# A change to a kernel

A Trainium2 kernel in raw Bass. Each change is traced through the code before it is run; then its result is given, and at the end why.

## The inputs

From the reference program:

~~~python
D_MODEL = 2048
BATCH = 1
SEQ = 256
DEPTH = 1
PLE_DIM = 256
A_HEADS = 16
A_KV_GROUPS = 4
A_REP = A_HEADS // A_KV_GROUPS
HEAD_DIM = 64
A_WIDTH = A_HEADS * HEAD_DIM
A_KV_WIDTH = A_KV_GROUPS * HEAD_DIM
CMP_LEN = 32
CMP_STRIDE = 16
CMP_RATIO = CMP_LEN // CMP_STRIDE
SEL_BLOCK = 64
SEL_TOP_N = 16
WINDOW = 512
Q_BLOCK = 128
FORCE_BONUS = 1000.0
B_WIDTH = D_MODEL // 2
B_GROUPS = 8
B_GROUP_DIM = B_WIDTH // B_GROUPS
B_CHUNK = 128
N_BRANCHES = 2
NEG = -1e30
EPS = 1e-6
IN_SPLITS = [A_WIDTH,
             6 * A_KV_WIDTH,
             3 * A_HEADS,
             A_WIDTH,
             2 * B_WIDTH,
             B_WIDTH,
             N_BRANCHES * D_MODEL]
IN_WIDTH = int(sum(IN_SPLITS))
SPLIT_IDX = [int(c) for c in np.cumsum(IN_SPLITS)[:-1]]
DEPTH_2 = 2
N_META = 16
GRID_W = 64
EPS_2 = 1e-5
N_EVEN = (DEPTH_2 + 1) // 2
N_ODD = DEPTH_2 // 2
SSD_HEAD_DIM = 64
SSD_WIDTH = D_MODEL
SSD_HEADS = SSD_WIDTH // SSD_HEAD_DIM
SSD_GROUPS = 8
SSD_STATE = 128
def setup_inputs(seed=0):
    out = dict(first_inputs(seed))
    for name, value in second_inputs(seed + 1).items():
        if name != "x":
            out[name + "_2"] = value
    return out
def setup_inputs(seed=0):
    import zlib
    import numpy as np
    out = dict(_drawn_inputs(seed))
    spreads = {}
    factors = {'cmp_pe_k': 8.0,
     'cmp_w1_k': 3.673,
     'cmp_w2_k': 3.627,
     'cmp_pe_v': 5.703,
     'ln_v_g': 7.526,
     'ln_v_b': 8.0,
     'sgu_b': 4.974,
     'e_norm_g_2': 3.155,
     'e_conv_b_2': 3.18,
     'e_ssd_norm_g_2': 4.87,
     'e_dw_b_2': 7.323,
     'e_ln_g_2': 8.0,
     'e_ln_b_2': 8.0,
     'o_norm_g_2': 8.0,
     'o_rpb_2': 8.0,
     'final_norm_g_2': 22.166,
     'e_D_2': 37.911}
    for name, (base, spread) in spreads.items():
        noise = np.random.default_rng([zlib.crc32(name.encode()), seed]).standard_normal(out[name].shape)
        drawn = base * np.exp(spread * noise) if base else spread * noise
        out[name] = __import__('jax').numpy.asarray(drawn.astype(out[name].dtype))
    for name, factor in factors.items():
        out[name] = (out[name] * factor).astype(out[name].dtype)
    return out
~~~

## The kernel

This version passes the check below. Parts that the changes do not touch are left out, as marked.

~~~python
from contextlib import ExitStack
import concourse.bass as bass
from concourse import mybir
F = mybir.dt.float32
R = mybir.dt.float32r
ALU = mybir.AluOpType
ACT = mybir.ActivationFunctionType
AX = mybir.AxisListType
ds = bass.ds
P = 128
D = 2048
DT = D // P
S1 = 256
META = 16
T2 = S1 + META
HD = 64
NEG = -1e30
UNITS = 32
HEADS, GROUPS = 16, 4
CMP_LEN, CMP_STRIDE = 32, 16
# ... lines 21 to 23 left out
BW = 1024
BG = 8
EPS1 = 1e-6
SH, SG, SN = 32, 8, 128
K5, K31 = 5, 31
EPS2 = 1e-5
GRID = 64
KH, KWIN = 4, 16
# ... lines 32 to 39 left out
E_GG = E_GV + D
(R_FINAL, R_ENORM, R_SSD, R_ONORM, R_LNG, R_LNB, R_DWB, R_LNV) = range(8)
R_DW = 8
R_CW = R_DW + K31
R_CB = R_CW + 2 * K5
R_META = R_CB + 2
NROW = R_META + META
# ... lines 47 to 53 stand in the diff
            ("gv", 4, 16, 8), ("dt", 0, 1, 1), ("gg", 4, 16, 8), ("xs", 4, 16, 8), ("bc", 4, 16, 8),
            ("zb2", 4, 16, 8), ("z2", 4, 16, 8), ("oa", 4, 16, 8), ("ob", 4, 16, 8),
            ("v", 4, 16, 8), ("kq", 8, 32, 16), ("z3", 4, 16, 8), ("o3", 4, 16, 8)]
class Stream:
    def __init__(self, name, its, chunks, pairs, c0, p0):
        self.name, self.its, self.chunks, self.pairs, self.c0, self.p0 = name, its, chunks, pairs, c0, p0
        self.end = c0 + chunks
        self.ppi = pairs // its if its else pairs
ST = {}
_c = _p = 0
for _n, _i, _k, _q in _STREAMS:
    ST[_n] = Stream(_n, _i, _k, _q, _c, _p)
# ... lines 66 to 96 left out
class Steps:
    def __init__(self, eng, sem):
        self.eng, self.sem, self.n = eng, sem, 0
    def do(self, ins):
        ins.then_inc(self.sem, 1)
        self.n += 1
    def sync(self, back=0):
        self.eng.wait_ge(self.sem, self.n - back)
def build(nc, A, out):
    with ExitStack() as ctx:
        def sb(name, shape, dt=F):
            return ctx.enter_context(nc.sbuf_tensor(name, shape, dt))
        sems = {}
        def S(name):
            if name not in sems:
                sems[name] = ctx.enter_context(nc.semaphore(name))
            return sems[name]
# ... lines 114 to 116 left out
        MH = sb("op_hi", [P, DT, T2], R)
        ML = sb("op_lo", [P, DT, T2], R)
        RES = sb("residual", [P, DT, T2])
        PC = sb("param_cols", [P, DT, NROW])
        ident = sb("ident", [P, P])
        ones = sb("ones", [P, P])
        fold = {"gate": sb("fold_gate", [P, 48]), "dt": sb("fold_dt", [P, 64])}
        triF = sb("tri_f", [P, P])
        triB = sb("tri_b", [P, P])
        rstd = sb("rstd", [P, T2])
        ms = sb("ms", [P, T2])
        slopes = sb("slopes", [P, HEADS])
        nslopes = sb("nslopes", [P, HEADS])
# ... lines 130 to 135 stand in the diff
        def ar(off, *dims):
            n = 1
            for d in dims:
                n *= d
            assert off + n <= AN, (off, dims)
            v = arena[:, off:off + n]
            if len(dims) == 1:
                return v
            names = "abcd"[:len(dims)]
            kw = {names[i]: dims[i] for i in range(len(dims))}
            return v.rearrange(f"p ({' '.join(names)}) -> p {' '.join(names)}", **kw)
# ... lines 147 to 154 stand in the diff
        PR = ar(11392, D)
        qkvT = ar(0, 20, S1)
# ... lines 157 to 160 left out
        def a_bank(U, h):
            qb, branch = U % 4 // 2, U % 2
            n = P * (qb + 1)
            return ps[:, 1 + 2 * h if qb else 4 + h, n * branch:n * branch + n]
        DM = ar(19860, 384)
        OA = ar(11392, 8, S1)
        LP = CMP_LEN // 2
# ... lines 168 to 173 stand in the diff
        Pc = ar(15424, 2, HEADS, NC)
        PcT = ar(10880, 2, 2, P)
# ... lines 176 to 197 left out
        GA = ar(2048, 16, S1)
# ... lines 199 to 209 left out
        PH, PL = MH[:, 6:8, 0:S1], ML[:, 6:8, 0:S1]
# ... lines 211 to 242 left out
        KT = ar(0, DT, T2 + META)
# ... lines 244 to 254 left out
        def both(b, step, lo, n, o=slice(0, P)):
# ... lines 256 to 262 left out
        MV = ar(14848, DT, P)
# ... lines 264 to 266 left out
        tab_dram = nc.dram_tensor("rpb_table", [SH, 7, P], F, kind="Internal").ap()
        bias_dram = nc.dram_tensor("bias_by_column", [4, 16, SH * 7, 32], F, kind="Internal").ap()
        cum_dram = nc.dram_tensor("cum_rows", [2 * SH, T2], F, kind="Internal").ap()
# ... lines 270 to 287 left out
        hi8 = [r[:, :].rearrange("p (t n) -> p t n", t=8) for r in whi]
        lo8 = [r[:, :].rearrange("p (t n) -> p t n", t=8) for r in wlo]
        landed = [S(f"chunk_landed_{i}") for i in range(RING)]
        hi_ready, half_done = S("hi_ready"), S("half_done")
        lo_sem = {"dve": S("lo_dve"), "pool": S("lo_pool")}
        acc_free = S("acc_free")
        src_ready, mh_ready, ml_ready = S("src_ready"), S("mh_ready"), S("ml_ready")
# ... lines 295 to 314 left out
        def lo_wait(eng, c, n):
            who, count = LO[2 * c + n]
            eng.wait_ge(lo_sem[who], count)
# ... lines 318 to 327 left out
        def load_stream(sp_eng, name, between=None):
            s = ST[name]
            w, col, row = SRC[name]
            per = s.chunks // s.pairs
            for i in range(s.chunks):
                r = row + 8 * (i % per)
                at = col + 256 * (i // per)
                load_chunk(sp_eng, s, i, wide[(s.c0 + i) % RING], w[:, r:r + 8, at:at + 256])
                if between is not None:
                    between(i)
        def split_hi(act, c, n):
            if c >= CHUNKS:
                return
            if n == 0:
                act.wait_ge(landed[c % RING], 16 * (c // RING + 1))
            if c >= 2:
                same = KIND[c] == KIND[c - 2]
                act.wait_ge(half_done, 2 * c + n - 3 if same else 2 * c - 2)
            nc.scalar.activation(hi_view(c, n), half_view(raw[c % RING], c, n), ACT.Copy).then_inc(hi_ready, 1)
# ... lines 347 to 361 left out
        def stream_side(eng, kind, name, evac=None, extra=None, pre=None):
# ... lines 363 to 406 left out
        def stream_pe(pe, name, NT=S1, off=0, tile0=0, need=None, lo=0, hi=None):
            s = ST[name]
            for i in range(lo, s.chunks if hi is None else hi):
                for n in range(2):
                    multiply(pe, s, i, n, NT, off, tile0, need)
        def narrow(pe, name, n, NT):
# ... lines 413 to 415 left out
            for h in range(2):
                lo_wait(pe, c, h)
# ... lines 418 to 421 left out
            mm.then_inc(half_done, 2)
        def pairof(par):
            return slice(2 * par, 2 * par + 2)
        def split_op_act(act, name, src, hi, per, free_at=0, only=None):
            g0, n = SPL[name]
            if free_at:
                act.wait_ge(half_done, 2 * free_at)
            for g in range(n) if only is None else [only]:
                act.wait_ge(src_ready, g0 + g + 1)
                nc.scalar.activation(hi(g), src(g), ACT.Copy).then_inc(mh_ready, 1)
        def split_op_dve(dve, name, src, hi, lo, g):
# ... lines 433 to 442 stand in the diff
        NORM = {n: i for i, n in enumerate(["cf"])}
        sq_done, sq_used, sq_total = S("sq_done"), S("sq_used"), S("sq_total")
        def hi_scaled(act, name, src, row, g, free_at):
            g0, _ = SPL[name]
            act.wait_ge(half_done, 2 * free_at)
# ... lines 448 to 451 left out
            ins.then_inc(mh_ready, 1)
        def lo_scaled(dve, name, src, row, g):
            g0, _ = SPL[name]
            dve.wait_ge(mh_ready, g0 + g + 1)
            for t in range(4 * g, 4 * g + 4):
                x = src(t)
                NT = x.shape[-1]
                ins = nc.vector.scalar_tensor_tensor(out=ML[:, t, 0:NT], in0=x, scalar=PC[:, t, row:row + 1],
                                                     in1=MH[:, t, 0:NT].bitcast(F), op0=ALU.mult, op1=ALU.subtract)
            ins.then_inc(ml_ready, 1)
        def square_pair(act, e, j, src):
# ... lines 463 to 465 left out
            nc.scalar.activation(SQ_PSUM if (e, j) == (0, 0) else o, src, ACT.Square).then_inc(sq_done, 1)
# ... lines 467 to 473 left out
        def total_pe(pe, e, bank, NT):
            pe.wait_ge(sq_used, 7 * e + 7)
            for k in range(2):
                mm = nc.tensor.matmul(ps[:, bank, 0:NT], ones[:, :], SQZ[:, 0, k, 0:NT], start=(k == 0), stop=(k == 1))
            mm.then_inc(sq_total, 1)
        block = ctx.enter_context(nc.Block())
# ... lines 480 to 489 stand in the diff
                       W_in[:, :, C_GATE:C_ZA])
            for n in ("kvw", "zuz", "merge"):
                load_stream(sp_eng, n)
            s = ST["ple"]
            for i in range(2):
                load_chunk(sp_eng, s, i, raw[(s.c0 + i) % RING][:, :].rearrange("p (t n) -> p t n", t=2),
# ... lines 496 to 503 left out
            sp_eng.wait_ge(S("cum_rows_ready"), 2)
            for d in range(2):
                nc.sync.dma_start(cum_dram[d * SH:(d + 1) * SH, :], CF[0:SH, d, :]).then_inc(S("cum_stored"), 16)
            sp_eng.wait_ge(S("cum_stored"), 32)
            sp_eng.wait_ge(S("tri_free"), 1)
            def load_rows(G, hp):
                if G > 0:
                    sp_eng.wait_ge(S("seg_exp"), 4 * G - 2 + 2 * hp)
                src = bass.AP(cum_dram.tensor, G * (4 * T2) + hp * 2 * T2,
                              [[0, P], [SH * T2, 2], [T2, 2], [1, T2]])
                nc.sync.dma_start(ROWS[:, hp], src).then_inc(S(f"rows_landed_{hp}"), 16)
# ... lines 515 to 524 left out
            def load_bias(H):
                sp_eng.wait_ge(S("bias_used"), max(0, 2 * (H // 2) - 4) + SEED)
                for t in range(4):
                    src = bass.AP(bias_dram.tensor, (t * 16 * SH + H) * 7 * 32 + (KH - 1) * 32,
# ... lines 529 to 547 left out
            for part in range(2):
                for tt in (1, 0):
                    cols = slice(512 * part, 512 if part == 0 else D)
# ... lines 551 to 554 left out
        def _(pool):
            g = Steps(pool, S("pool_step"))
            def side(name):
                stream_side(pool, "pool", name)
# ... lines 559 to 582 left out
            def load_w1(j):
                nm = "kv"[j]
                landed = S(f"w1_landed_{nm}")
# ... lines 586 to 602 stand in the diff
            g.do(nc.gpsimd.iota(dmi[:, 0:P], pattern=[[-1, P]], base=0, channel_multiplier=1))
            g.do(nc.gpsimd.iota(dmi[:, P:384], pattern=[[-1, S1]], base=P, channel_multiplier=1))
# ... lines 605 to 607 left out
            g.do(nc.gpsimd.affine_select(out=MC, in_=MC, compare_op=ALU.is_ge, fill=0.0, base=-(CMP_LEN - 1),
# ... lines 609 to 629 left out
            for h in range(HEADS):
                r = NC * (h % 8)
                nc.gpsimd.dma_start(VCB[h // 8][r:r + NC, (h % 8) * HD:(h % 8 + 1) * HD],
                                    VCN[0:NC, (h // 4) * HD:(h // 4 + 1) * HD]).then_inc(S("vcb_landed"), 16)
            side("qb")
# ... lines 635 to 643 stand in the diff
            for n in ("upa", "upb", "out1", "pgate", "gv"):
                side(n)
            pool.wait_ge(ml_ready, sum(SPL["merged"]))
# ... lines 647 to 698 left out
            for t in range(4):
                for half in range(2):
                    n = SH * 7 // 2
                    src = bass.AP(tab_dram.tensor, half * n * P + GRID - 1 + WIN0[t] - 16 * t, [[P, n], [-1, 16], [1, 32]])
# ... lines 703 to 723 left out
            g.do(nc.gpsimd.affine_select(out=m[:, 16:64], in_=m[:, 16:64], compare_op=ALU.is_ge, fill=NEG,
                                         base=7 - 16, pattern=[[-1, 48]], channel_multiplier=1))
            g.sync()
            for t in range(4):
                for r in range(KH):
                    o = HD * (t % 2)
                    nc.gpsimd.dma_start(MQ[o + r:o + HD:KH, t // 2, :], MW[16 * t:16 * t + 16, WIN0[t]:WIN0[t] + 32]).then_inc(S("mask_spread"), 16)
# ... lines 731 to 740 left out
        def _(act):
            a = Steps(act, S("act_step"))
            def side(name, evac=None, **kw):
                stream_side(act, "act", name, evac, **kw)
# ... lines 745 to 749 left out
            def copy_to(dst, fn, NT, scale=1.0):
                def evac(j, par):
                    nc.scalar.activation(tiles(dst, j), ps[:, pairof(par), 0:NT], fn,
                                         scale=scale).then_inc(acc_free, 1)
                return evac
# ... lines 755 to 819 stand in the diff
            act.wait_ge(half_done, 2 * ST["gate"].end)
            g_ = GT[0:6 * HEADS, :]
            nc.scalar.activation(g_, ps[0:6 * HEADS, 2 * (ST["gate"].p0 % 2), 0:S1], ACT.Copy).then_inc(acc_free, 1)
            act.wait_ge(S("cmp_shifted"), 1)
            nc.scalar.activation(Pc, Pc, ACT.Exp).then_inc(S("cmp_exp"), 1)
            def kvw_extra(i):
# ... lines 826 to 829 left out
                if i == 2:
                    act.wait_ge(S("cmp_psum"), CMP_PSUM["pct"])
                    nc.scalar.activation(PcT[0:120], ps[0:120, 6, :].rearrange("p (a b n) -> p a b n", a=2, b=2),
                                         ACT.Copy).then_inc(S("pct_ready"), 1)
            side("kvw", copy_to(qkvT[:, 16:20], ACT.Copy, S1), extra=kvw_extra)
            zu = ST["zuz"]
            def zuz_to(j):
# ... lines 837 to 839 left out
                nc.scalar.activation(dst, ps[:, 2 * ((zu.p0 + j) % 2), :].rearrange("p (a n) -> p a n", a=2), ACT.Copy).then_inc(acc_free, 1)
            def attn_exp(U):
                b, n = U % 2, P * (U % 4 // 2 + 1)
                act.wait_ge(S("a_negmax"), U + 1)
                for h in range(2):
                    ins = nc.scalar.activation(SOb[:, b, h, 0:n], SOb[:, b, h, 0:n], ACT.Exp, bias=small[:, 2 * b + h:2 * b + h + 1],
                                               accum_out=small[:, 8 + 2 * b + h:9 + 2 * b + h])
                ins.then_inc(S("a_exp"), 1)
            def attn_pt(U):
# ... lines 849 to 851 left out
                qb = U % 4 // 2
# ... lines 853 to 1064 left out
                def evac(par):
                    dst = ZB2.rearrange("p (h i) n -> p i h n", h=2)[:, ds(G + 0, 1)].rearrange("p a h n -> p (a h) n")
                    nc.scalar.activation(dst, ps[:, pairof(par), 0:T2], ACT.Copy).then_inc(acc_free, 1)
                return evac
            for pr in range(2 * SG):
                G = pr // 2
# ... lines 1071 to 1159 left out
            def vo_copies(tq, part):
                cols = slice(512 * tq, 512 * tq + 512)
# ... lines 1162 to 1185 left out
            def soft_exp(U):
                b = U % 2
                act.wait_ge(S("n_negmax"), U + 1)
                for e in range(2):
                    ins = nc.scalar.activation(SO[b][:, AT[e]:AT[e] + NW], SO[b][:, AT[e]:AT[e] + NW], ACT.Exp, bias=small[:, 16 + 2 * b + e:17 + 2 * b + e],
                                               accum_out=small[:, 20 + 2 * b + e:21 + 2 * b + e])
# ... lines 1192 to 1224 left out
            def out_squares(j):
                act.wait_ge(S("out_psum"), j + 1)
                for tt in range(2):
                    ins = nc.scalar.activation(SQO[:, j % 2, tt], ps[:, 4 + j % 4, S1 * tt:S1 * tt + S1], ACT.Square,
                                               accum_out=small[:, 32 + 8 * tt + j:33 + 8 * tt + j])
# ... lines 1230 to 1233 left out
            act.wait_ge(S("factor_ms"), 7)
            nc.scalar.activation(small[:, 50:52], small[:, 48:50], ACT.Sqrt).then_inc(S("factor_rt"), 1)
            act.wait_ge(S("out_factor"), 1)
            for part in range(2):
# ... lines 1238 to 1240 left out
                nc.scalar.activation(o, o, ACT.Copy, scale=small[:, 52:53]).then_inc(S("out_by_act"), 1)
        @block.vector
        def _(dve):
            v = Steps(dve, S("dve_step"))
            V = nc.vector
            def side(name, evac=None, **kw):
                stream_side(dve, "dve", name, evac, **kw)
# ... lines 1248 to 1250 left out
            def tl(j, base=0):
                return slice(base + 2 * j, base + 2 * j + 2)
            v.do(V.memset(small[:, :], 0.0))
# ... lines 1254 to 1314 stand in the diff
                        dve.wait_ge(S("pc_psum"), k + 1)
                        V.tensor_copy(PC[:, 4 * k:4 * k + 4, :],
                                      ps[:, 4 + k, 0:4 * NROW].rearrange("p (a n) -> p a n", a=4)).then_inc(S("pc_ready"), 1)
# ... lines 1318 to 1324 stand in the diff
                    for b in range(2):
                        win = bass.AP(src.tensor, src.offset + b, [src.ap[0], [CMP_STRIDE, NC], [2, LP]])
# ... lines 1327 to 1344 stand in the diff
                o = slice(HD * e, HD * e + HD)
                ins = V.tensor_copy(KBD[o, :, e, :], ps[o, 5, 0:HID].rearrange("p (g n) -> p g n", g=GROUPS))
            ins.then_inc(S("kcd_ready"), 1)
            side("kvs")
# ... lines 1349 to 1358 left out
            V.tensor_tensor(Pc3, Pc3, cmx.unsqueeze(2).to_broadcast([P, 32, NC]), ALU.subtract).then_inc(S("cmp_shifted"), 1)
            def swap_halves(br, t):
                src = qkvT[:, 12 + 4 * br + t, :]
                V.tensor_copy(KX[0:HD, 2 * br + t, :], src[HD:P])
                V.tensor_copy(KX[HD:P, 2 * br + t, :], src[0:HD]).then_inc(S("kx_ready"), 1)
# ... lines 1364 to 1387 left out
            def attn_soft(U):
# ... lines 1389 to 1392 left out
                for h in range(2):
                    H = 2 * (U // 4) + h
# ... lines 1395 to 1399 left out
            def attn_norm(U):
                b, qb, branch = U % 2, U % 4 // 2, U % 2
# ... lines 1402 to 1459 left out
                    V.tensor_scalar(ms[:, 0:S1], ps[:, 5, 0:S1], 1.0 / BW, EPS1, ALU.mult, ALU.add).then_inc(S("factor_ms"), 1)
# ... lines 1461 to 1526 left out
                def evac(j, par):
                    r = RES[:, tl(j), off:off + NT]
                    ins = V.tensor_tensor(r, r, ps[:, pairof(par), 0:NT], ALU.add).then_inc(acc_free, 1)
# ... lines 1530 to 1662 left out
            def conv31(tile, part):
# ... lines 1664 to 1676 left out
                for n in range(cuts[part], cuts[part + 1]):
                    d = taps[n] - mid
                    lo, hi = max(0, -d), T2 - max(0, d)
# ... lines 1680 to 1730 left out
            def conv5(name, half):
                def evac(j, par):
                    def col(k, c):
                        return PC[:, 2 * j + k, c:c + 1]
                    x = [ps[:, 2 * par + k, 0:T2] for k in range(2)]
                    o = [XBC[:, 16 * half + 2 * j + k, :] for k in range(2)]
                    for k in range(2):
                        v.do(V.tensor_scalar(o[k], x[k], col(k, R_CW + 4 + half), col(k, R_CB + half), ALU.mult, ALU.add))
                    for tap in (0, 1, 3, 4):
                        d = tap - 2
                        lo, hi = max(0, -d), T2 - max(0, d)
                        for k in range(2):
                            last = tap == 4 and k == 1
                            v.sync(0 if last else 1)
                            ins = V.scalar_tensor_tensor(out=o[k][:, lo:hi], in0=x[k][:, lo + d:hi + d], scalar=col(k, R_CW + 2 * tap + half),
                                                         in1=o[k][:, lo:hi], op0=ALU.mult, op1=ALU.add)
                            if last:
                                ins.then_inc(acc_free, 1)
                            else:
                                v.do(ins)
# ... lines 1751 to 1754 left out
            v.do(V.tensor_tensor(LNB[:, 0:2, :], LND[:, 0:2, :], ps[:, 4, 0:128].rearrange("p (a n) -> p a n", a=2), ALU.subtract))
            v.do(V.tensor_tensor(LNB[0:META, 2, :], LND[0:META, 2, :], ps[0:META, 4, 128:192], ALU.subtract))
            v.sync()
            dve.sem_inc(S("tri_free"), 1)
            side("bc", conv5("bc", 1), extra=conv_tile(8))
            v.sync()
# ... lines 1761 to 1767 stand in the diff
                if h % 2 == 0:
                    dve.wait_ge(S(f"rows_landed_{h // 2}"), 16 * G + 16)
                if n >= 3:
                    dve.wait_ge(S("y_psum"), n - 2 + SEED)
                both = [w[0:META, 2, :].rearrange("p (d h) -> p d h", d=2)[:, :, n:n + 1].to_broadcast([META, 2, META]) for w in (LNB, LND)]
# ... lines 1773 to 1794 left out
            def masked_cb(G):
# ... lines 1796 to 1798 left out
                for d, st, lo, hi, at in SSD_COLS:
                    n = P if st < 2 else META
                    m = (triF, triB)[d]
                    src, o = ps[0:n, 6 + min(st, 1), :], 0
# ... lines 1803 to 1869 left out
                V.tensor_scalar(YRS, ps[:, 4, 0:T2], 1.0 / D, EPS2, ALU.mult, ALU.add).then_inc(S("factor_ms"), 1)
# ... lines 1871 to 1958 left out
                    V.tensor_scalar(ms[:, :], ps[:, 4, 0:T2], 1.0 / D, EPS2, ALU.mult, ALU.add).then_inc(S("factor_ms"), 1)
# ... lines 1960 to 2086 left out
            V.tensor_scalar(small[:, 48:50], small[:, 48:50], 1.0 / D, EPS2, ALU.mult, ALU.add).then_inc(S("factor_ms"), 1)
            at = slice(S1 * 7, D)
            V.tensor_tensor(onat[:, 0, at], ps[:, 7, 0:S1], FNG[:, at], ALU.mult).then_inc(S("out_ready"), 1)
            dve.wait_ge(S("factor_rt"), 7)
            V.reciprocal(small[:, 52:54], small[:, 50:52]).then_inc(S("out_factor"), 1)
# ... lines 2092 to 2099 left out
        @block.tensor
        def _(pe):
            T = nc.tensor
# ... lines 2103 to 2184 stand in the diff
                mm = T.matmul(ps[:, 6, 2 * NC * at:2 * NC * at + 2 * NC], qkvT[:, i, P * qb:P * qb + P],
                              KBD[:, i // 2].rearrange("p e n -> p (e n)"), start=True, stop=True)
                if at == HEADS - 1:
                    mm.then_inc(S("cmp_psum"), 1)
            for i in range(4):
                for n in range(2):
                    multiply(pe, ST["kvs"], i, n, S1)
                    if (i, n) == (0, 1):
                        pe.wait_ge(S("kcd_ready"), 1)
                        pe.wait_ge(acc_free, ST["kvs"].p0)
# ... lines 2195 to 2232 left out
            def a_scores(i):
                G = i // 2
# ... lines 2235 to 2239 left out
                for U in range(4 * i, 4 * i + 4):
                    qb, branch = U % 4 // 2, U % 2
# ... lines 2242 to 2246 left out
            def a_turn(U):
                b, blocks = U % 2, U % 4 // 2 + 1
# ... lines 2249 to 2257 left out
            def a_sums(i):
                G = i // 2
# ... lines 2260 to 2266 left out
                for U in range(4 * i, 4 * i + 4):
                    qb, branch = U % 4 // 2, U % 2
# ... lines 2269 to 2403 left out
            for pr in range(2 * SG):
                G = pr // 2
# ... lines 2406 to 2539 left out
~~~

## The check

Each version is built for the chip and then run in the instruction-level simulator with its race detector on. The run must end, and the outputs must be finite and agree with the reference within bounds. A version can fail by a data race, a semaphore race, a deadlock, NaN or inf, wrong values, a read of memory that it has not written, or a refusal by the build. The simulator fills memory that was never written with NaN and refuses most reads of bytes that still belong to an earlier tile. The race detector takes semaphore waits and drains, with what follows from them, as order. Queue order serves between TensorE's matmuls and transposes, except in the row-tile case below; on another engine it does not order a compute instruction's write after an earlier compute instruction's read, whatever the distance. It also counts as data races, when nothing orders them, two engines on one PSUM bank and 32-partition quadrant, reads included; two matmuls from different row tiles of one tiling mode into one bank and quadrant; and two Pool instructions in which different Q7 cores both read or both write the same 16 partitions, the cores being counted from each operand's start partition. A wait on an engine's compute instruction covers its earlier compute instructions. Most reads of SBUF or PSUM bytes last written under another tensor's name are refused, padding included.

## Change 1, to the kernel above

~~~diff
--- before.py
+++ after.py
@@ -47,7 +47,7 @@
 CH = 2048
 RING = 4
 SEED = 3
-FILL = 5
+FILL = 4
 _STREAMS = [("kvc", 1, 4, 2), ("qa", 1, 4, 2), ("qb", 1, 4, 2), ("kvs", 1, 4, 2), ("gate", 0, 1, 1), ("kvw", 1, 4, 2), ("zuz", 8, 32, 16),
             ("merge", 8, 32, 16), ("ple", 0, 2, 8), ("upa", 2, 8, 8), ("upb", 2, 8, 8),
             ("out1", 4, 16, 8), ("pgate", 4, 16, 8),
@@ -130,6 +130,7 @@
         gates = sb("gates", [P, 2, 3 * HEADS])
         small = sb("small", [P, 64])
         Dcol = sb("d_cols", [P, DT])
+        d_rows = sb("d_rows", [P, 2 * DT])
         AN = 20352
         arena = sb("arena", [P, AN])
         ps = ctx.enter_context(nc.psum_tensor("ps", [P, 8, 512], F))
@@ -147,8 +148,7 @@
         HID = GROUPS * NC
         SQX = ar(16724, 2, 4, T2)
         xnat = ar(14336, 2, D)
-        sq_out = ar(2048, 4, 1024)
-        H1 = [ar(at, 4, S1) for at in (1024, 3072, 4096, 8640)]
+        hnat = ar(0, 2, D)
         NGR = ar(18432, P)
         GC = ar(18560, DT)
         DG = ar(18640, 2, P)
@@ -168,6 +168,7 @@
         W1 = [ar(6144, LP, HD), ar(10240, LP, HD)]
         W2 = [ar(5120, P), ar(5248, HD)]
         peT = ar(5376, 2, 2, LP)
+        pe_rows = ar(5440, 2, P)
         KB = [ar(18900, LP, GROUPS, NC), ar(7680, LP, GROUPS, NC)]
         GT = ar(7168, S1)
         VCB = [ar(12928, 512), ar(9216, 512)]
@@ -433,10 +434,8 @@
             g0, n = SPL[name]
             dve.wait_ge(mh_ready, g0 + g + 1)
             nc.vector.tensor_tensor(lo(g), src(g), hi(g).bitcast(F), ALU.subtract).then_inc(ml_ready, 1)
-        X_BANK = (0, 4, 2, 6)
-        X_PARTS = [(tt, half) for half in range(2) for tt in range(2)]
-        def x_psum(g):
-            return ps[:, X_BANK[g]:X_BANK[g] + 2, :].rearrange("p b (a n) -> p (b a) n", a=2)
+        def h1_psum(g):
+            return ps[:, 2 * g:2 * g + 2, :].rearrange("p b (a n) -> p (b a) n", a=2)
         def op(t, NT, n=4, tile0=0, off=0):
             return lambda g: t[:, tile0 + n * g:tile0 + n * (g + 1), off:off + NT]
         norm_sq, norm_ms, norm_rt = S("norm_sq"), S("norm_ms"), S("norm_rt")
@@ -480,10 +479,27 @@
         @block.sync
         def _(sp_eng):
             nc.sync.dma_start(NGR[0:DT], A["norm_g"].rearrange("a (t n) -> (a t) n", t=DT)).then_inc(S("norm_g_landed"), 16)
-            for part, (tt, half) in enumerate(X_PARTS):
-                cols = slice(1024 * half, 1024 * half + 1024)
+            for part in range(4):
+                tt, cols = part // 2, slice(1024 * (part % 2), 1024 * (part % 2) + 1024)
                 nc.sync.dma_start(xnat[:, tt, cols], A["x"][0, P * tt:P * tt + P, cols]).then_inc(S(f"x_landed_{part}"), 16)
-            for n in ("kvc", "qa", "qb", "kvs"):
+            def load_params(i):
+                if i != 1:
+                    return
+                rows = [("e_norm_g_2", R_ENORM), ("e_ssd_norm_g_2", R_SSD),
+                        ("o_norm_g_2", R_ONORM), ("e_ln_g_2", R_LNG), ("e_ln_b_2", R_LNB), ("e_dw_b_2", R_DWB)]
+                srcs = [(A[n], r, 1) for n, r in rows]
+                srcs += [(A["final_g"].rearrange("(a n) -> a n", a=1), R_FINAL, 1),
+                         (A["e_dw_w_2"][0][0:16], R_DW, 16),
+                         (A["e_dw_w_2"][0][16:K31], R_DW + 16, K31 - 16),
+                         (A["e_conv_w_2"][0].rearrange("k (h n) -> (k h) n", h=2), R_CW, 2 * K5),
+                         (A["e_conv_b_2"].rearrange("a (h n) -> (a h) n", h=2), R_CB, 2),
+                         (A["meta_tokens_2"], R_META, META)]
+                for src, r, n in srcs:
+                    nc.sync.dma_start(PR[r:r + n, :], src).then_inc(S("params_landed"), 16)
+                nc.sync.dma_start(PR[R_LNV:R_LNV + 1, 0:BW], A["ln_v_g"]).then_inc(S("params_landed"), 16)
+                nc.sync.dma_start(PR[R_LNV:R_LNV + 1, BW:D], A["ln_v_b"]).then_inc(S("params_landed"), 16)
+            load_stream(sp_eng, "kvc", between=load_params)
+            for n in ("qa", "qb", "kvs"):
                 load_stream(sp_eng, n)
             s = ST["gate"]
             load_chunk(sp_eng, s, 0, raw[s.c0 % RING][:, 0:DT * 48].rearrange("p (t n) -> p t n", t=DT),
@@ -586,17 +602,16 @@
                 for half in range(2):
                     o = slice(HD * half, HD * (half + 1))
                     nc.gpsimd.dma_start(W1[j][o], A[f"cmp_w1_{nm}"][0].rearrange("(l b) d e -> b d l e", b=2)[half]).then_inc(landed, 16)
-                    for b in range(2):
-                        nc.gpsimd.dma_start(peT[o, j, b], A[f"cmp_pe_{nm}"][0].rearrange("(l b) d -> b d l", b=2)[b],
-                                            allow_slow_non_contiguous=True).then_inc(landed, 16)
                 for half in range(2 - j):
                     nc.gpsimd.dma_start(W2[j][0:HD, HD * half:HD * (half + 1)], A[f"cmp_w2_{nm}"][0]).then_inc(landed, 16)
+            for j in range(2):
+                for half in range(2):
+                    nc.gpsimd.dma_start(pe_rows[0:CMP_LEN, j, HD * half:HD * half + HD], A[f"cmp_pe_{'kv'[j]}"][0]).then_inc(S("pe_landed"), 16)
             load_w1(0)
             load_w1(1)
             pool.wait_ge(S("pc_ready"), 4)
             side("qa")
-            pool.wait_ge(S("xT_copied"), 4)
-            pool.wait_ge(S("x_diag"), 4)
+            pool.wait_ge(S("xT_copied"), 7)
             dci = dc_i.bitcast(mybir.dt.int32).rearrange("p (a n) -> p a n", a=2)
             g.do(nc.gpsimd.iota(dci, pattern=[[P, 2], [-CMP_STRIDE, NC]], base=-(CMP_LEN - 1), channel_multiplier=1))
             dmi = DMi.bitcast(mybir.dt.int32)
@@ -635,9 +650,7 @@
             side("kvs")
             one("gate")
             side("kvw")
-            for half in range(2):
-                src = bass.AP(A["e_D_2"].tensor, half, [[0, HD], [2, DT]])
-                nc.gpsimd.dma_start(Dcol[HD * half:HD * (half + 1), :], src, allow_slow_non_contiguous=True).then_inc(S("d_landed"), 16)
+            nc.gpsimd.dma_start(d_rows[:, :], bass.AP(A["e_D_2"].tensor, 0, [[0, P], [1, 2 * DT]])).then_inc(S("d_landed"), 16)
             for n in ("zuz", "merge"):
                 side(n)
             one("ple", 2)
@@ -755,65 +768,31 @@
             def in_psum(fn, name, j):
                 x = ps[:, pairof((ST[name].p0 + j) % 2), 0:T2]
                 nc.scalar.activation(x, x, fn).then_inc(S("gate_in_psum"), 1)
-            def x_square(part):
-                tt, half = X_PARTS[part]
+            for part in range(4):
+                tt, cols = part // 2, slice(1024 * (part % 2), 1024 * (part % 2) + 1024)
                 act.wait_ge(S(f"x_landed_{part}"), 16)
-                nc.scalar.activation(sq_out[:, part, :], xnat[:, tt, 1024 * half:1024 * half + 1024], ACT.Square, scale=D ** -0.5,
-                                     accum_out=ms[:, 2 * half + tt:2 * half + tt + 1]).then_inc(S("x_squared"), 1)
-            def x_split_hi(g_):
-                act.wait_ge(S("h1_psum"), g_ + 2)
-                for t in range(4 * g_, 4 * g_ + 4):
-                    nc.scalar.activation(MH[:, t, 0:S1], x_psum(g_)[:, t % 4, :], ACT.Copy, scale=GC[:, t:t + 1]).then_inc(S("xh_ready"), 1)
-            x_square(0)
-            x_square(1)
-            act.wait_ge(S("x_diag"), 1)
-            x_split_hi(0)
-            x_split_hi(1)
+                nc.scalar.activation(hnat[:, tt, cols], xnat[:, tt, cols], ACT.Square, scale=D ** -0.5,
+                                     accum_out=ms[:, part:part + 1]).then_inc(S("x_squared"), 1)
+                if part % 2 == 1:
+                    act.wait_ge(S("factor_ms"), tt + 1)
+                    nc.scalar.activation(ms[:, 6 + tt:7 + tt], ms[:, 4 + tt:5 + tt], ACT.Sqrt).then_inc(S("factor_rt"), 1)
             split_hi(act, 0, 0)
-            x_split_hi(2)
-            split_hi(act, 0, 1)
-            x_split_hi(3)
-            split_hi(act, 1, 0)
-            split_hi(act, 1, 1)
-            x_square(2)
-            x_square(3)
-            def load_params():
-                rows = [("e_norm_g_2", R_ENORM), ("e_ssd_norm_g_2", R_SSD),
-                        ("o_norm_g_2", R_ONORM), ("e_ln_g_2", R_LNG), ("e_ln_b_2", R_LNB), ("e_dw_b_2", R_DWB)]
-                srcs = [(A[n], r, 1) for n, r in rows]
-                srcs += [(A["final_g"].rearrange("(a n) -> a n", a=1), R_FINAL, 1),
-                         (A["e_dw_w_2"][0], R_DW, K31),
-                         (A["e_conv_w_2"][0].rearrange("k (h n) -> (k h) n", h=2), R_CW, 2 * K5),
-                         (A["e_conv_b_2"].rearrange("a (h n) -> (a h) n", h=2), R_CB, 2),
-                         (A["meta_tokens_2"], R_META, META)]
-                for src, r, n in srcs:
-                    nc.scalar.dma_start(PR[r:r + n, :], src).then_inc(S("params_landed"), 16)
-                nc.scalar.dma_start(PR[R_LNV:R_LNV + 1, 0:BW], A["ln_v_g"]).then_inc(S("params_landed"), 16)
-                nc.scalar.dma_start(PR[R_LNV:R_LNV + 1, BW:D], A["ln_v_b"]).then_inc(S("params_landed"), 16)
-            load_params()
-            def x_root(i):
-                if i == 0:
-                    act.wait_ge(S("factor_ms"), 2)
-                    nc.scalar.activation(ms[:, 6:8], ms[:, 4:6], ACT.Sqrt).then_inc(S("factor_rt"), 2)
             def silu_hidden(j):
                 act.wait_ge(S("hid_summed"), j + 1)
                 nc.scalar.activation(hid[j][0:HD], ps[0:HD, 4, HID * j:HID * j + HID].rearrange("p (g n) -> p g n", g=GROUPS),
                                      ACT.Silu).then_inc(S("hid_act"), 1)
-            def h1_hi(g_):
+            for g_ in range(4):
                 act.wait_ge(src_ready, g_ + 1)
-                act.wait_ge(half_done, 2 * ST["qa"].end - 2 if g_ < 2 else 2 * ST["qa"].end)
-                nc.scalar.activation(op(MH, S1)(g_), H1[g_], ACT.Copy).then_inc(mh_ready, 1)
-            def h1_early(i):
-                if i == 3:
-                    h1_hi(0)
-                    h1_hi(1)
-            side("kvc", extra=x_root)
-            side("qa", pre=h1_early)
-            h1_hi(2)
-            h1_hi(3)
-            act.wait_ge(acc_free, ST["qb"].p0)
+                nc.scalar.activation(op(MH, S1)(g_), h1_psum(g_), ACT.Copy).then_inc(mh_ready, 1)
+                if g_ == 0:
+                    split_hi(act, 0, 1)
+                if g_ == 2:
+                    split_hi(act, 1, 0)
+            split_hi(act, 1, 1)
+            side("kvc", copy_to(qkvT[:, 8:12], ACT.Copy, S1))
+            side("qa", copy_to(qkvT[:, 0:4], ACT.Copy, S1, scale=HD ** -0.5))
             side("qb", copy_to(qkvT[:, 4:8], ACT.Copy, S1, scale=HD ** -0.5),
-                 extra=lambda i: silu_hidden(0) if i == 1 else None)
+                 extra=lambda i: silu_hidden(0) if i == 0 else None)
             silu_hidden(1)
             side("kvs", copy_to(qkvT[:, 12:16], ACT.Copy, S1))
             one("gate")
@@ -1254,61 +1233,50 @@
             v.sync()
             for n in ("n_acc",):
                 dve.sem_inc(S(n), SEED)
-            def raw_copy(g_):
-                dve.wait_ge(S("xh_ready"), 4 * g_ + 4)
-                V.tensor_copy(RES[:, 4 * g_:4 * g_ + 4, META:T2], x_psum(g_)).then_inc(S("xT_copied"), 1)
-            def x_split_lo(g_):
-                for t in range(4 * g_, 4 * g_ + 4):
-                    dve.wait_ge(S("xh_ready"), t // 2 * 2 + 2)
-                    V.scalar_tensor_tensor(out=ML[:, t, 0:S1], in0=x_psum(g_)[:, t % 4, :], scalar=GC[:, t:t + 1],
-                                           in1=MH[:, t, 0:S1].bitcast(F), op0=ALU.mult, op1=ALU.subtract).then_inc(S("xl_ready"), 1)
+            def raw_copy(g_, lo, n):
+                V.tensor_copy(RES[:, 4 * g_:4 * g_ + 4, META + lo:META + lo + n], h1_psum(g_)[:, :, lo:lo + n]).then_inc(S("xT_copied"), 1)
             def h1_scale(g_):
                 for t in range(4 * g_, 4 * g_ + 4):
-                    ins = V.scalar_tensor_tensor(out=H1[g_][:, t % 4, :], in0=RES[:, t, META:T2], scalar=GC[:, t:t + 1], in1=rstd[:, 0:S1],
-                                                 op0=ALU.mult, op1=ALU.mult)
+                    o = h1_psum(g_)[:, t % 4, :]
+                    ins = V.scalar_tensor_tensor(out=o, in0=o, scalar=GC[:, t:t + 1], in1=rstd[:, 0:S1], op0=ALU.mult, op1=ALU.mult)
                 ins.then_inc(src_ready, 1)
             def h1_lo(g_):
                 dve.wait_ge(mh_ready, g_ + 1)
-                V.tensor_tensor(op(ML, S1)(g_), H1[g_], op(MH, S1)(g_).bitcast(F), ALU.subtract).then_inc(ml_ready, 1)
+                V.tensor_tensor(op(ML, S1)(g_), h1_psum(g_), op(MH, S1)(g_).bitcast(F), ALU.subtract).then_inc(ml_ready, 1)
+            def x_factor(tt):
+                dve.wait_ge(S("x_squared"), 2 * tt + 2)
+                V.scalar_tensor_tensor(out=ms[:, 4 + tt:5 + tt], in0=ms[:, 2 * tt:2 * tt + 1], scalar=EPS1, in1=ms[:, 2 * tt + 1:2 * tt + 2],
+                                       op0=ALU.add, op1=ALU.add).then_inc(S("factor_ms"), 1)
+            def x_diag(tt):
+                dve.wait_ge(S("factor_rt"), tt + 1)
+                v.do(V.reciprocal(ms[:, 8 + tt:9 + tt], ms[:, 6 + tt:7 + tt]))
+                v.sync()
+                V.tensor_scalar(DG[:, tt], ident[:, :], ms[:, 8 + tt:9 + tt], None, ALU.mult).then_inc(S("x_diag"), 1)
             dve.wait_ge(S("h1_psum"), 1)
-            V.tensor_copy(GC, ps[:, 7, 0:DT]).then_inc(S("x_diag"), 1)
-            dve.wait_ge(S("x_diag"), 1)
-            x_split_lo(0)
-            raw_copy(0)
-            x_split_lo(1)
-            x_split_lo(2)
-            x_split_lo(3)
-            raw_copy(1)
-            raw_copy(2)
-            raw_copy(3)
-            dve.wait_ge(S("x_squared"), 4)
-            V.scalar_tensor_tensor(out=ms[:, 4:6], in0=ms[:, 0:2], scalar=EPS1, in1=ms[:, 2:4], op0=ALU.add, op1=ALU.add) \
-                .then_inc(S("factor_ms"), 2)
-            dve.wait_ge(S("factor_rt"), 2)
-            v.do(V.reciprocal(ms[:, 8:10], ms[:, 6:8]))
-            v.sync()
+            V.tensor_copy(GC, ps[:, 7, S1:S1 + DT]).then_inc(S("x_diag"), 1)
             for tt in range(2):
-                V.tensor_scalar(DG[:, tt], ident[:, :], ms[:, 8 + tt:9 + tt], None, ALU.mult).then_inc(S("x_diag"), 1)
-            dve.wait_ge(S("h1_psum"), 6)
-            V.tensor_copy(rstd[:, 0:S1], ps[:, 6, 0:S1]).then_inc(S("x_diag"), 1)
+                for g_ in range(3):
+                    dve.wait_ge(S("h1_psum"), 4 * tt + g_ + 2)
+                    if tt and g_ == 2:
+                        x_factor(1)
+                    raw_copy(g_, P * tt, P)
+                if tt == 0:
+                    x_factor(0)
+                x_diag(tt)
+            dve.wait_ge(S("h1_psum"), 11)
+            V.tensor_copy(rstd[:, 0:S1], ps[:, 7, S1:2 * S1]).then_inc(S("x_diag"), 1)
             dve.wait_ge(S("x_diag"), 4)
-            dve.wait_ge(S("xT_copied"), 4)
-            def x_evac(base, scale):
-                def evac(j, par):
-                    V.scalar_tensor_tensor(out=qkvT[:, base + 2 * j:base + 2 * j + 2, :], in0=ps[:, pairof(par), 0:S1], scalar=scale,
-                                           in1=rstd[:, 0:S1].unsqueeze(1).to_broadcast([P, 2, S1]), op0=ALU.mult, op1=ALU.mult) \
-                        .then_inc(acc_free, 1)
-                return evac
-            def h1_first(i):
-                if i == 3:
-                    h1_scale(0)
-                    h1_scale(1)
-            def h1_rest(i):
-                if i < 2:
-                    h1_scale(2 + i)
-                if i == 3:
-                    h1_lo(0)
-                    h1_lo(1)
+            h1_scale(0)
+            h1_scale(1)
+            h1_lo(0)
+            h1_scale(2)
+            h1_lo(1)
+            dve.wait_ge(S("h1_psum"), 12)
+            raw_copy(3, 0, S1)
+            dve.wait_ge(S("xT_copied"), 7)
+            h1_scale(3)
+            h1_lo(2)
+            h1_lo(3)
             def raw_x(i):
                 if i == 3:
                     for k in range(4):
@@ -1318,7 +1286,11 @@
                     dve.wait_ge(S("pc_ready"), 4)
                     V.tensor_copy(RES[:, :, 0:META], PC[:, :, R_META:NROW])
             def blocks(j):
-                dve.wait_ge(S(f"w1_landed_{'kv'[j]}"), 16 * (8 - j))
+                if j == 0:
+                    dve.wait_ge(S("pe_psum"), 1)
+                    v.do(V.tensor_copy(peT, ps[:, 5, 0:2 * CMP_LEN].rearrange("p (j l b) -> p j b l", j=2, b=2)))
+                    v.sync()
+                dve.wait_ge(S(f"w1_landed_{'kv'[j]}"), 16 * (4 - j))
                 for gq in range(GROUPS):
                     o = slice(HD * (gq % 2), HD * (gq % 2) + HD)
                     src = qkvT[o, 8 + 2 * j + gq // 2, :]
@@ -1327,18 +1299,19 @@
                         ins = V.tensor_tensor(KB[j][HD * b:HD * b + HD, :, gq, :].rearrange("p l n -> p n l"), win,
                                               peT[o, j, b:b + 1, :].to_broadcast([HD, NC, LP]), ALU.add)
                 ins.then_inc(S("kb_ready"), 1)
+            def key_blocks(i):
+                if i == 2:
+                    dve.wait_ge(acc_free, ST["qa"].p0)
+                    blocks(0)
             def value_blocks(i):
                 if i == 0:
-                    blocks(0)
+                    blocks(1)
                 if i == 1:
-                    blocks(1)
                     v.do(V.memset(KBD, 0.0))
                 if i == 2:
                     v.sync()
-            side("kvc", x_evac(8, 1.0), extra=h1_first)
-            side("qa", x_evac(0, HD ** -0.5), pre=h1_rest, extra=raw_x)
-            h1_lo(2)
-            h1_lo(3)
+            side("kvc", extra=raw_x)
+            side("qa", extra=key_blocks)
             side("qb", extra=value_blocks)
             dve.wait_ge(S("cmp_psum"), CMP_PSUM["kc"])
             for e in range(2):
@@ -1761,7 +1734,11 @@
             dve.sem_inc(S("conv31_state"), 1)
             dve.wait_ge(acc_free, ST["zb2"].p0)
             v.sync()
-            dve.wait_ge(S("d_landed"), 32)
+            dve.wait_ge(S("d_landed"), 16)
+            for half in range(2):
+                o = slice(HD * half, HD * half + HD)
+                v.do(V.tensor_copy(Dcol[o, :], d_rows[o, :].rearrange("p (t h) -> p t h", h=2)[:, :, half]))
+            v.sync()
             dve.wait_ge(S("pool_built"), BUILT["ends_zeroed"])
             def seg(n):
                 G, h = n // 4, n % 4
@@ -2103,82 +2080,61 @@
             pe.wait_ge(S("consts_ready"), 3)
             pe.wait_ge(S("folds_ready"), 1)
             pe.wait_ge(S("norm_g_landed"), 16)
-            T.transpose(ps[:, 7, 0:DT], NGR[0:DT, :], ident[0:DT, 0:DT]).then_inc(S("h1_psum"), 1)
+            T.transpose(ps[:, 7, S1:S1 + DT], NGR[0:DT, :], ident[0:DT, 0:DT]).then_inc(S("h1_psum"), 1)
             def x_turn(t, tt):
-                return T.transpose(x_psum(t // 4)[:, t % 4, P * tt:P * tt + P], xnat[:, tt, t * P:t * P + P], ident[:, :])
-            for part, (tt, half) in enumerate(X_PARTS):
+                return T.transpose(h1_psum(t // 4)[:, t % 4, P * tt:P * tt + P], xnat[:, tt, t * P:t * P + P], ident[:, :])
+            for part in range(4):
                 pe.wait_ge(S(f"x_landed_{part}"), 16)
-                if part == 2:
-                    pe.wait_ge(S("x_diag"), 1)
-                for t in range(8 * half, 8 if half == 0 else 12):
-                    mm = x_turn(t, tt)
-                    if tt == 1 and t % 4 == 3:
+                for t in range(8 * (part % 2), 8 * (part % 2) + 8):
+                    if part >= 2 and t % 4 == 0 and t < 12:
+                        pe.wait_ge(S("xT_copied"), t // 4 + 1)
+                    if (part, t) == (1, 14):
+                        pe.wait_ge(S("x_diag"), 1)
+                    if t < DT - 1:
+                        mm = x_turn(t, part // 2)
+                    if t % 4 == 3:
                         mm.then_inc(S("h1_psum"), 1)
+            for tt in range(2):
+                pe.wait_ge(S("x_diag"), tt + 2)
+                T.matmul(ps[:, 7, S1 + P * tt:S1 + P * tt + P], ones[:, :], DG[:, tt], start=True, stop=True).then_inc(S("h1_psum"), 1)
+            pe.wait_ge(S("x_diag"), 4)
             for i in range(FILL):
                 T.matmul(ps[:, 7, S1:2 * S1], ident[:, :], xnat[:, 0, S1 * i:S1 * i + S1], start=True, stop=True)
-            for t in range(12, DT):
-                for tt in range(2):
-                    mm = x_turn(t, tt)
+            for tt in range(2):
+                mm = x_turn(DT - 1, tt)
             mm.then_inc(S("h1_psum"), 1)
-            def rstd_rows():
-                pe.wait_ge(S("x_diag"), 3)
-                pe.wait_ge(S("xT_copied"), 4)
-                for tt in range(2):
-                    mm = T.matmul(ps[:, 6, P * tt:P * tt + P], ones[:, :], DG[:, tt], start=True, stop=True)
-                mm.then_inc(S("h1_psum"), 1)
-            def multiply_x(c, n):
-                p = c // 2
-                o = ps[:, 2 * (p % 2) + n, 0:S1]
-                if p >= 2 and c % 2 == 0 and n == 0:
-                    pe.wait_ge(acc_free, p - 1)
-                if c == 0 and n == 0:
-                    pe.wait_ge(S("xT_copied"), 1)
-                if c == 2 and n == 0:
-                    pe.wait_ge(S("xT_copied"), 3)
-                def tile_wait(sem, t):
-                    if c < 2 and n == 0:
-                        pe.wait_ge(S(sem), t + 1)
-                pe.wait_ge(hi_ready, 2 * c + n + 1)
-                for k in range(8):
-                    t = 8 * (c % 2) + k
-                    tile_wait("xh_ready", t)
-                    T.matmul(o, hi8[c % 2][:, k, n * P:(n + 1) * P], MH[:, t, 0:S1], start=(c % 2 == 0 and k == 0), stop=False)
-                for k in range(8):
-                    t = 8 * (c % 2) + k
-                    tile_wait("xl_ready", t)
-                    T.matmul(o, hi8[c % 2][:, k, n * P:(n + 1) * P], ML[:, t, 0:S1], start=False, stop=False)
-                lo_wait(pe, c, n)
-                for k in range(8):
-                    mm = T.matmul(o, lo8[c % 2][:, k, n * P:(n + 1) * P], MH[:, 8 * (c % 2) + k, 0:S1], start=False,
-                                  stop=(c % 2 == 1 and k == 7))
-                mm.then_inc(half_done, 1)
             def raw_x(i):
                 if i == 3:
-                    pe.wait_ge(S("params_landed"), 13 * 16)
+                    pe.wait_ge(S("params_landed"), 14 * 16)
                     for k in range(4):
                         for a_ in range(4):
                             mm = T.transpose(ps[:, 4 + k, NROW * a_:NROW * (a_ + 1)], PR[0:NROW, (4 * k + a_) * P:(4 * k + a_ + 1) * P],
                                              ident[0:NROW, 0:NROW])
                         mm.then_inc(S("pc_psum"), 1)
+            def turn_pe():
+                pe.wait_ge(S("pe_landed"), 64)
+                pe.wait_ge(S("pc_ready"), 4)
+                for j in range(2):
+                    mm = T.transpose(ps[:, 5, CMP_LEN * j:CMP_LEN * (j + 1)], pe_rows[0:CMP_LEN, j, :], ident[0:CMP_LEN, 0:CMP_LEN])
+                mm.then_inc(S("pe_psum"), 1)
             def hidden(j):
                 pe.wait_ge(S("kb_ready"), j + 1)
                 for l in range(LP):
                     mm = T.matmul(ps[0:HD, 4, HID * j:HID * j + HID], W1[j][:, l, :], KB[j][:, l].rearrange("p g n -> p (g n)"),
                                   start=(l == 0), stop=(l == LP - 1))
                 mm.then_inc(S("hid_summed"), 1)
-            for c in range(ST["qa"].end):
-                for n in range(2):
-                    multiply_x(c, n)
-                if c == 2:
-                    rstd_rows()
-            raw_x(3)
-            stream_pe(pe, "qb", need="h1", hi=2)
-            pe.wait_ge(S("pc_ready"), 4)
+            for i in range(4):
+                stream_pe(pe, "kvc", need="h1", lo=i, hi=i + 1)
+                raw_x(i)
+            stream_pe(pe, "qa", hi=2)
+            turn_pe()
+            stream_pe(pe, "qa", lo=2)
+            stream_pe(pe, "qb", hi=1)
             hidden(0)
-            stream_pe(pe, "qb", lo=2, hi=3)
+            stream_pe(pe, "qb", lo=1, hi=2)
             pe.wait_ge(S("hid_act"), 1)
             T.matmul(ps[:, 5, 0:HID], W2[0][0:HD, :], hid[0][0:HD].rearrange("p g n -> p (g n)"), start=True, stop=True).then_inc(S("cmp_psum"), 1)
-            stream_pe(pe, "qb", lo=3)
+            stream_pe(pe, "qb", lo=2)
             hidden(1)
             def block_scores(at):
                 qb, i = at // (HEADS // 2), at % (HEADS // 2)
~~~

### Trace

1. Inventory of hunks, in order.
- `FILL` goes 5 to 4.
- `d_rows` is added: 128 bytes per partition.
- `sq_out` and `H1` go; `hnat` = arena 0..4096.
- `pe_rows` = arena 5440..5696.
- `h1_psum(g)` = banks 2g, 2g+1 replaces `x_psum`.
- SP: x parts reordered, parameters loaded after kvc chunk 1, sem `params_landed`.
- Pool: `peT` DMAs replaced by four `pe_rows` DMAs; wait `xT_copied` 7; one DMA for `d_rows`.
- ACT: squares, roots, MH copies, evacuations of kvc and qa.
- DVE: raw copies, in-place scaling in PSUM, `x_factor`, `x_diag`, `blocks`, `Dcol` copies.
- PE: x transposes, rstd rows, generic streams, `turn_pe`, shifted `hidden`.

2. `h1_psum` counts. The norm transpose gives 1. Part 0 (t=3, 7) gives 2, 3; part 1 gives 4, 5; part 2 gives 6, 7; part 3 gives 8, 9. At t=15 no transpose is issued, so `mm` is still t=14's, which carried no increment before. The two ones-matmuls give 10, 11, and tile 15 gives 12. DVE waits `4 * tt + g_ + 2` = 2, 3, 4, then 6, 7, 8, then 11 and 12. They match.

3. Does a transpose meet a DVE read in a bank? Part 2 waits `xT_copied` 1 at t=0 and 2 at t=4; part 3 waits 3 at t=8. Those are the three first-half copies. Bank 7 held the norm transpose at columns 256..272, and `(part, t) == (1, 14)` waits `x_diag` 1, the increment of the GC copy. Tile 12 and 13 use bank 6, which DVE has not touched. This closes.

4. `x_diag`: GC 1, DG[0] 2, DG[1] 3, rstd copy 4. PE waits `tt + 2` = 2, 3, then 4 before FILL overwrites bank 7 columns 256..511. FILL i=3 reads xnat columns 768..1023, all landed. Tile 14's data sits in bank 7 columns 0..255; the Trainium skill's PSUM page says `first_mm` clears bits and not data, so it survives. Tile 15 then overwrites columns 256..511 and group 3 is first read after `h1_psum` 12.

5. RMS chain. Columns `ms[:, part]` with part = 2tt + half; `x_factor(tt)` sums 2tt and 2tt+1 after `x_squared` 2tt+2. ACT waits `factor_ms` tt+1, DVE waits `factor_rt` tt+1. ACT stops at part 1 until DVE has made three copies, none of which needs ACT, so no cycle. For tt=1, DVE needs `x_squared` 4; ACT reaches it once `factor_ms` 1 has released the first root. Both semaphores end at 2 as before, so the later constants 7 still fit. `v.sync()` stands between the reciprocal and its use as a scalar.

6. In-place scaling. `h1_scale(0)` writes bytes that `raw_copy(0)` read on the same engine. The wait `x_diag` 4 is on a later DVE instruction and covers those reads. `h1_scale(3)` is covered by `xT_copied` 7 (3+3+1). ACT waits `src_ready` g+1, and `h1_lo(g)` waits `mh_ready` g+1. Between them the two engines are on different groups, hence different banks. One PSUM tensor input per instruction holds: `rstd` and `MH` are in SBUF.

7. Does PE write bank 0 for kvc while `h1_lo(0)` still reads it? Pair 0 uses banks 0 and 1, exactly group 0. The body of `multiply` is left out, so whether `need="h1"` waits `ml_ready` before the first matmul is not visible. If it waited only `mh_ready` first, this would be a bank conflict. It remains the open risk. Pair 1 uses banks 2 and 3 after chunk 0 has consumed ML tiles 0..7, so `h1_lo(1)` is done. Parameter transposes use banks 4..7 after kvc chunk 3, whose ML operands cover groups 2 and 3.

8. Parameters. Sources: 6 + final 1 + dw 2 + conv 1 + bias 1 + meta 1 = 12, plus two halves of the last row = 14. PE waits `14 * 16`. The split `[0:16]` and `[16:K31]` fills rows 8..38. PR = 11392..13440 overlaps neither xnat (14336 up), hnat nor W1[1] (10240..11264). No cycle: SP issues them after chunk 1, PE needs them after chunk 3.

9. Position encodings. `pe_landed` reaches 4·16 = 64. Both halves of the 128 columns are filled on 32 rows, so the transpose reads written bytes only. `p (j l b) -> p j b l` gives entry 2l+b, the same as the old DRAM pattern. pe_rows ends at 5696, below W1[0] at 6144; peT ends at 5440. Other arena views are left out. `w1_landed` gets 2 + (2-j) = 4-j DMAs, equal to the wait.

10. Bank 5: `turn_pe` waits `pc_ready` 4, so DVE's parameter reads are over. The next write there, the W2[0] product, follows `hid_act` 1, which follows `hidden(0)`, which follows `kb_ready` 1, issued after the peT copy. Bank 4: `hidden(1)` comes after `hid_act` 1, so ACT's first Silu read is finished.

11. `key_blocks`: kvc is now evacuated by ACT, and DVE waits `acc_free` 2, all kvc pairs, before reading qkvT tiles 8..11. Its wait on `pe_psum` needs PE past qa chunk 1. DVE is in the extra of chunk 2 by then, so its share of those chunks would be issued; the interior of `stream_side` is left out. Silu 0 moves to qb i=0 on ACT and `hidden(0)` to after qb chunk 0, a matched shift by one.

12. ACT's evacuation writes qkvT 2048..3072 over `hnat`. Both writes are ACT's, and a PE wait on `hi_ready` followed by ACT's wait on PE's `half_done` orders them. Pool's first-read protection: `pc_ready` 4 already follows all h1 work on DVE, and `xT_copied` 7 follows every xnat read on PE, FILL included. Dropping its `x_diag` wait is harmless.

13. `Dcol`: `d_rows` entry 2t+half goes to partitions 64·half.., matching the old step 2 and offset half. One DMA makes 16, DVE waits 16, and `v.sync()` follows. Growth is 128 bytes; the total cannot be formed, since ring allocations are left out.

14. Weighing. Every visible count, bank and range closes. The riskiest new access is PE's first kvc matmul into bank 0 while group 0 lives there; the line meant to close it is `stream_pe(pe, "kvc", need="h1", ...)`, with its body unseen. Nothing printed shows a fault, so a pass is forecast, with a data race in that bank as the likeliest alternative.

Verdict before the run: it passes the check (chance of passing: 72 in 100).

### Result

The version passed the check.

## Why change 1 passed

A near version failed with a data race:

~~~text
RaceCondition: Serialization hazard (Pool instruction with Q7 core 0 reading SBUF partitions 64-79 then Pool instruction with Q7 core 4 reading SBUF partitions 64-79): the earlier instruction is Pool instruction #94 and engine Pool is only synchronized with Pool instructions through #75 when the current instruction issues; two Q7 cores both reading, or both writing, the same 16 SBUF partitions at the same time can corrupt data and hang the Pool engine (seen on trn2 hardware). Make the Pool engine wait for the earlier instruction's completion before it issues the current one.
Earlier instruction:
[cut]
~~~

From that version to this one:

~~~diff
--- before.py
+++ after.py
@@ -652,8 +652,4 @@
             side("kvw")
             nc.gpsimd.dma_start(d_rows[:, :], bass.AP(A["e_D_2"].tensor, 0, [[0, P], [1, 2 * DT]])).then_inc(S("d_landed"), 16)
-            pool.wait_ge(S("d_landed"), 16)
-            for half in range(2):
-                o = slice(HD * half, HD * half + HD)
-                nc.gpsimd.tensor_copy(Dcol[o, :], d_rows[o, :].rearrange("p (t h) -> p t h", h=2)[:, :, half]).then_inc(S("d_ready"), 1)
             for n in ("zuz", "merge"):
                 side(n)
@@ -1739,5 +1735,9 @@
             dve.wait_ge(acc_free, ST["zb2"].p0)
             v.sync()
-            dve.wait_ge(S("d_ready"), 2)
+            dve.wait_ge(S("d_landed"), 16)
+            for half in range(2):
+                o = slice(HD * half, HD * half + HD)
+                v.do(V.tensor_copy(Dcol[o, :], d_rows[o, :].rearrange("p (t h) -> p t h", h=2)[:, :, half]))
+            v.sync()
             dve.wait_ge(S("pool_built"), BUILT["ends_zeroed"])
             def seg(n):
~~~

The easiest place to break is where `Dcol` is built from `d_rows`. In the near version Pool did it with two `nc.gpsimd.tensor_copy` calls. The message's rule is that two Q7 cores must not both read, or both write, the same 16 partitions unless Pool first waits for the earlier instruction. Cores are counted from the operand's start partition. With `half` = 1 the copy starts at partition 64, so core 0 reads partitions 64-79. A following Pool instruction whose operand starts at 0 has core 4 read those same partitions. The message cuts off before naming the instructions, but the two Pool copies and their waits are all that the repair takes off Pool, and only the copy with `half` = 1 reads partitions 64-79 with core 0, so #94 is that copy. The later one likely belongs to `side("gv")`. Its increment of `d_ready` was awaited in the printed lines only by DVE, and `pool.wait_ge(S("d_landed"), 16)` covers only the DMA. Pool was synchronized only through #75.

Here Pool only issues the DMA into `d_rows`. The copies are `v.do(V.tensor_copy(Dcol[o, :], ...))` on the Vector engine, behind `dve.wait_ge(S("d_landed"), 16)` and followed by `v.sync()`, so the Pool copy that started at partition 64 is gone. The values match: entry 2t + half goes to column t of half `half`, as the removed DMA with step 2 did.

The reworked x path holds too: `h1_psum` runs to 12, `xT_copied` to 7 and `x_diag` to 4, matching their waits.

On a chip. No chip run of this version is shown, and a pass in the simulator leaves that open.

The trace in hindsight. Steps 2 to 6 carried the forecast by recounting the new transposes, copies and in-place scaling. Step 13 closed the `Dcol` data path and its count of 16, but never asked why the copies sit on the Vector engine, so it missed the Q7 core hazard that the near version met. Step 7 left open whether PE's first `kvc` matmul can write bank 0 before `h1_lo(0)` has read it. Step 11 rested on the unprinted body of `stream_side`, and step 9 on arena views left out. The pass settles these for the simulator's check only; it does not show which line orders bank 0.

To carry over. When a small copy over a partition range starting at 64 is placed on Pool, count the Q7 cores from that start and require a Pool wait on its completion or an explicit Pool drain before a Pool instruction starting at 0 touches the same partitions; or check that the copy runs on the Vector engine behind the DMA's semaphore.
